# A change to a kernel

A Trainium2 kernel in Tile. Each change is traced through the code before it is run; then its result is given, and at the end why.

## The inputs

From the reference program:

~~~python
D_MODEL = 1024
BATCH = 1
SEQ = 512
DEPTH = 2
CHUNK = 64
N_META = 16
ROPE_THETA = 10000.0
EPS = 1e-6
A_HEADS = 4
A_DK = 128
A_DV = 128
A_CONV = 4
B_HEADS = 4
B_DH = 128
IDX_HEADS = 8
IDX_DIM = 64
TOPK_MAX = 256
TOPK_DIV = 4
Q_BLOCK = 64
D_FF = 2816
FFN_CONV = 3
A_WIDTH = A_HEADS * A_DV
B_WIDTH = B_HEADS * B_DH
IN_SPLITS = (A_HEADS * A_DK, A_HEADS * A_DK, A_WIDTH, A_WIDTH, A_HEADS, A_HEADS,
             B_WIDTH, B_DH, B_DH, IDX_HEADS * IDX_DIM, IDX_DIM, IDX_HEADS)
IN_COLS = sum(IN_SPLITS)
SPLIT_POINTS = tuple(int(c) for c in np.cumsum(IN_SPLITS)[:-1])
kernel_name = "hybrid_gdn_dsa_convffn_meta"
_drawn_inputs = setup_inputs
def setup_inputs(seed: int = 0) -> dict:
    key = jax.random.key(seed)
    ks = jax.random.split(key, 24)
    L, D = DEPTH, D_MODEL
    f32 = jnp.float32
    def nrm(k, shape, scale):
        return jax.random.normal(k, shape, f32) * scale
    def gain(k, shape):
        return 1.0 + nrm(k, shape, 0.02)
    a_init = jax.random.uniform(ks[5], (L, A_HEADS), f32, 1.0, 16.0)
    dt = jnp.exp(jax.random.uniform(ks[6], (L, A_HEADS), f32, math.log(1e-3), math.log(1e-1)))
    return {
        "x": nrm(ks[0], (BATCH, SEQ, D), 1.0),
        "meta_tokens": nrm(ks[1], (N_META, D), 0.5),
        "norm_mix": gain(ks[2], (L, D)),
        "w_in": nrm(ks[3], (L, D, IN_COLS), D ** -0.5),
        "conv_a": nrm(ks[4], (L, A_CONV, 2 * A_HEADS * A_DK + A_WIDTH), 0.5),
        "a_log": jnp.log(a_init),
        "dt_bias": dt + jnp.log(-jnp.expm1(-dt)),
        "a_out_norm": gain(ks[7], (L, A_DV)),
        "q_norm": gain(ks[8], (L, B_DH)),
        "k_norm": gain(ks[9], (L, B_DH)),
        "kidx_norm": gain(ks[10], (L, IDX_DIM)),
        "w_branch_a": nrm(ks[11], (L, A_WIDTH, D), A_WIDTH ** -0.5),
        "w_branch_b": nrm(ks[12], (L, B_WIDTH, D), B_WIDTH ** -0.5),
        "w_gate": nrm(ks[13], (L, D, 2 * D), D ** -0.5),
        "b_gate": nrm(ks[14], (L, 2 * D), 0.1),
        "w_out": nrm(ks[15], (L, D, D), D ** -0.5),
        "norm_ffn": gain(ks[16], (L, D)),
        "w_up": nrm(ks[17], (L, D, 2 * D_FF), D ** -0.5),
        "conv_ffn": nrm(ks[18], (L, FFN_CONV, D_FF), 0.5),
        "w_down": nrm(ks[19], (L, D_FF, D), D_FF ** -0.5),
    }
def setup_inputs(seed=0):
    import zlib
    import numpy as np
    out = dict(_drawn_inputs(seed))
    spreads = {}
    factors = {'a_out_norm': 5.133,
     'q_norm': 8.0,
     'k_norm': 8.0,
     'kidx_norm': 4.836,
     'b_gate': 2.824,
     'norm_ffn': 2.952}
    for name, (base, spread) in spreads.items():
        noise = np.random.default_rng([zlib.crc32(name.encode()), seed]).standard_normal(out[name].shape)
        drawn = base * np.exp(spread * noise) if base else spread * noise
        out[name] = __import__('jax').numpy.asarray(drawn.astype(out[name].dtype))
    for name, factor in factors.items():
        out[name] = (out[name] * factor).astype(out[name].dtype)
    return out
~~~

## The kernel

This version passes the check below. Parts that the changes do not touch are left out, as marked.

~~~python
from contextlib import ExitStack
import numpy as np
import concourse.bacc as bacc
import concourse.bass as bass
import concourse.tile as tile
from concourse import mybir
from concourse.bass_utils import run_bass_kernel_spmd
F32 = mybir.dt.float32
F32R = mybir.dt.float32r
I32 = mybir.dt.int32
AF = mybir.ActivationFunctionType
ALU = mybir.AluOpType
PSUM = bass.MemoryType.PSUM
DRAM = bass.MemoryType.DRAM
L, D, T, NM, SEQ = 2, 1024, 528, 16, 512
KT = D // 128
FF = 2816
FT = FF // 128
EPS = 1e-6
BIG = 1e30
WC = 4
HI = 100000
SEL = -3e38
SP = 5
INV = -2e38
UP = (1, 3, 6, 8, 10, 13)
V_CONVA, V_CONVF, V_BG, V_AON = 0, 48, 114, 130
V_QN, V_KN, V_KI, V_ALOG, V_DT, V_END = 131, 132, 260, 324, 328, 332
C_ID = 0
C_TRI = 128
C_MK = C_TRI + 192
C_LM = C_MK + 128
C_I64 = C_LM + 384
C_M0 = C_I64 + 64
C_END = C_M0 + 144
E_CA, E_SA, E_CI, E_SI = 0, 320, 640, 800
E_TRI = 960
E_TOT = E_TRI + 384
E_SEL = E_TOT + 384
E_END = E_SEL + 384
F_C, F_S, F_END = 0, T, 2 * T
def _rope(dim):
    e = (np.arange(0, dim, 2, dtype=np.float32) / np.float32(dim)).astype(np.float64)
    inv = np.float32(1) / np.power(10000.0, e).astype(np.float32)
    ang = (np.arange(T, dtype=np.float32)[:, None] * inv[None, :]).astype(np.float64)
    return np.cos(ang).astype(np.float32), np.sin(ang).astype(np.float32)
def _tok(t):
    out = np.zeros((128, 5) + t.shape[1:], np.float32)
    out[:, 0] = t[:128]
    for i in range(4):
        out[:, i + 1] = t[NM + 128 * i:NM + 128 * i + 128]
    return out
def _consts():
    c = np.zeros((128, C_END), np.float32)
    e = np.zeros((128, E_END), np.float32)
    p = np.arange(128)
    c[:, C_ID:C_ID + 128] = np.eye(128)
    s, m = p[:, None], p[None, :] % 64
    tri = [(s < 16) & (s <= m), (s < 64) & (s <= m), (s >= 64) & (s - 64 <= m)]
    tot = [(s < 16) & (m >= 0), (s < 64) & (m >= 0), (s >= 64) & (m >= 0)]
    sel = [(s == m) & (m < 16), s == m, s - 64 == m]
    for i in range(3):
        c[:, C_TRI + 64 * i:C_TRI + 64 * i + 64] = tri[i][:, :64]
        e[:, E_TRI + 128 * i:E_TRI + 128 * i + 128] = tri[i]
        e[:, E_TOT + 128 * i:E_TOT + 128 * i + 128] = tot[i]
        e[:, E_SEL + 128 * i:E_SEL + 128 * i + 128] = sel[i]
    r, f = (p % 64)[:, None], np.arange(64)[None, :]
    c[:, C_MK:C_MK + 64] = f < r
    c[:, C_MK + 64:C_MK + 128] = f >= r
    for lv in range(6):
        b = 1 << lv
        c[:, C_LM + 64 * lv:C_LM + 64 * lv + 64] = ((r // (2 * b) == f // (2 * b)) & ((r // b) % 2 == 1)
                                                   & ((f // b) % 2 == 0))
    c[:, C_I64:C_I64 + 64] = r == f
    ca, sa = _rope(128)
    ci, si = _rope(64)
    e[:, E_CA:E_CA + 320] = _tok(ca).reshape(128, -1)
    e[:, E_SA:E_SA + 320] = _tok(sa).reshape(128, -1)
    e[:, E_CI:E_CI + 160] = _tok(ci).reshape(128, -1)
    e[:, E_SI:E_SI + 160] = _tok(si).reshape(128, -1)
    c[:64, C_M0 + NM + 64:C_M0 + 144] = -BIG
    co, so = _rope(128)
    f = np.concatenate([np.concatenate([co.T, co.T], 0), np.concatenate([so.T, -so.T], 0)], 1)
    return c, e, f
AR = 6720
def trunk(tc, a):
    nc = tc.nc
    es = ExitStack()
    with es:
        _trunk(es, tc, nc, a)
def _trunk(es, tc, nc, a):
    pool = lambda n, b, **k: es.enter_context(tc.tile_pool(name=n, bufs=b, **k))
    p1 = pool("p1", 1)
    pw = pool("pw", 2)
    p2 = pool("p2", 2)
    pp = {t: pool("ps_" + t, 2, space=PSUM) for t in "agsx"}
    dr = pool("dr", 1, space=DRAM)
    V, S, G, PE = nc.vector, nc.scalar, nc.gpsimd, nc.tensor
    mul, add, sub, mx, mn = ALU.mult, ALU.add, ALU.subtract, ALU.max, ALU.min
    def sm(shape, name="sm", tag="x"):
        t = pp[tag].tile([128, 512], F32, tag=tag, name=name)
        n = int(np.prod(shape[1:]))
        v = t[:shape[0], :n]
        if len(shape) == 2:
            return v
        names = "abcd"[:len(shape) - 1]
        return v.rearrange("p (%s) -> p %s" % (" ".join(names), " ".join(names)),
                           **{k: s for k, s in zip(names, shape[1:])})
    def acc(tag, n):
        return [pp[tag].tile([128, 512], F32, tag=tag, name="a") for _ in range(n)]
    cst = p1.tile([128, C_END], F32, name="cst")
    gains = p1.tile([128, 16 * L], F32, name="gains")
    hsrc = [a["h0"][:, k, :] for k in range(KT)]
    ident = cst[:, C_ID:C_ID + 128]
    onesr = p1.tile([128, 128], F32R, name="onesr")
    one = p1.tile([128, 1], F32, name="one")
    V.memset(one, 1.0)
    S.activation(onesr, one.to_broadcast([128, 128]), AF.Copy)
    wt = p2.tile([128, T], F32, tag="cv", name="wt", bufs=2)[:, :512]
    V.memset(wt, 0.0)
    wp = sm([128, 512], "wp", "a")
    for i in range(4):
        PE.matmul(wp, wt[:, :128], wt, start=(i == 0), stop=(i == 3))
    def cc(o, n):
        return cst[:, o:o + n]
    vecs = []
    def load_vec(l):
        v = p1.tile([128, V_END], F32, tag="vec", name=f"vec{l}")
        nc.scalar.dma_start(v, a["vec"][l])
        vecs.append(v)
    def rsqrt(y, x, n, E=None):
        E = E or V
        t = p2.tile([128, 16], F32, tag="rt", name="rt", bufs=2)[:y.shape[0], :n]
        if len(y.shape) == 3:
            t = t.rearrange("p (a b) -> p a b", a=y.shape[1])
        E.tensor_scalar(y.bitcast(I32), x.bitcast(I32), -0.5, float(0x5f3759df), op0=mul, op1=add)
        for _ in range(3):
            E.tensor_tensor(t, y, y, op=mul)
            E.scalar_tensor_tensor(t, t, -0.5, x, op0=mul, op1=mul)
            E.scalar_tensor_tensor(y, t, 1.5, y, op0=add, op1=mul)
    class Norm:
        def __init__(self, l, which):
            self.off = 16 * l + 8 * which
            self.x = []
            self.sq = p1.tile([128, T], F32, tag="sqacc", name="sqacc")
        def feed(self, k, hk, t0=0):
            g = gains[:, self.off + k:self.off + k + 1]
            x = p1.tile([128, 2, T], F32R, tag=f"X{k}", name=f"X{k}")
            S.activation(x[:, 0, t0:], hk[:, t0:], AF.Copy, scale=g)
            V.scalar_tensor_tensor(x[:, 1, t0:], hk[:, t0:], g, x[:, 0, t0:].bitcast(F32), op0=mul, op1=sub)
            self.x.append(x)
            if k == 0:
                S.activation(self.sq[:, t0:], hk[:, t0:], AF.Square)
            else:
                t = p2.tile([128, T], F32, tag="th", name="sqt", bufs=2)
                S.activation(t[:, t0:], hk[:, t0:], AF.Square)
                V.tensor_tensor(self.sq[:, t0:], self.sq[:, t0:], t[:, t0:], op=add)
        def stats(self, t0, tag):
            ps = sm([128, 5], "nps", tag)
            st = p1.tile([128, 5], F32, tag="st", name="st", bufs=2)
# ... lines 161 to 165 left out
            ms = p1.tile([128, 5], F32, tag="ms", name="ms", bufs=2)
# ... lines 167 to 170 left out
        def rows(self, after, tag):
            rb = p1.tile([128, T], F32, tag="rb", name="rb")
            b0, b1 = sm([128, 400], "rbp", tag), sm([128, 128], "rbp", tag)
            for i in range(5):
                with tc.issue_after(after[i // 4]):
                    n = NM if i == 0 else 128
                    o = b1 if i == 4 else b0[:, 0 if i == 0 else NM + 128 * (i - 1):][:, :n]
                    PE.matmul(o, self.st[:, i:i + 1].to_broadcast([128, 128]), ident[:, :n], start=True, stop=True)
            with tc.high_priority(HI):
                S.activation(rb[:, :400], b0, AF.Copy)
                S.activation(rb[:, 400:], b1, AF.Copy)
            self.rb = rb
    def weights(src, n):
        return two(stage(src, n), n)
    def stage(src, n):
        w = pw.tile([128, WC * 128], F32, tag="wst", name="wst", bufs=4)[:, :n]
        nc.sync.dma_start(w, src)
        return w
    def two(w, n):
        h = pw.tile([128, WC * 128], F32R, tag="wh", name="wh", bufs=3)[:, :n]
        lo = pw.tile([128, WC * 128], F32R, tag="wl", name="wl", bufs=3)[:, :n]
        with tc.high_priority(HI):
            if len(w.shape) == 3:
                h, lo = [t.rearrange("p (a b) -> p a b", a=w.shape[1]) for t in (h, lo)]
            S.activation(h, w, AF.Copy)
            V.tensor_tensor(lo, w, h.bitcast(F32), op=sub)
        return h, lo
    def spans(t0, halves=False):
        if t0 == NM and not halves:
            return [slice(t0, T)]
        m = (t0 + T) // 4 * 2
        return [slice(t0, m), slice(m, T)]
    def denses(srcs, kts, rhs, t0, tags, halves=False):
# ... lines 204 to 221 left out
    def dense(src, kts, rhs, t0, tag="a", halves=False):
        return denses([src], kts, rhs, t0, [tag], halves)[0]
    def seven(src, ks, ops, sums, X1, X2, C0, C1, C2, first, steps):
        def mm3(o, st, w, c, x):
            for ww, part in ((w[0], 0), (w[0], 1), (w[1], 0)):
                PE.matmul(o, ww[:, c:c + 128], x[:, part], start=st, stop=False, skip_group_check=True)
                st = False
        base, np_ = [0], []
        for k, n in ks:
            np_.append(n)
            base.append(base[-1] + n)
        def run(jobs, w, i, stride, off):
            for o, res, name, blk in jobs:
                for q in range(np_[i]):
                    mm3(o, first(res) if i == 0 and q == 0 else False, w, off * blk + stride * q, ops[base[i] + q][name])
        raw, ss, wa = [], [], []
        def load(i, u):
            k, n = ks[i]
            return stage(src[u][:, k * 128:k * 128 + 256 * n], 256 * n).rearrange("p (q c) -> p q c", q=n)
        def combine(i):
            r = raw[i]
            t12, t34 = [t[:, :256 * np_[i]].rearrange("p (a q c) -> p a q c", a=2, q=np_[i]) for t in sums(i)]
            A = [r[b // 2][:, :, 128 * (b % 2):128 * (b % 2) + 128] for b in range(4)]
            with tc.high_priority(HI):
                V.tensor_tensor(t12[:, 0], A[2], A[3], op=add)
                V.tensor_tensor(t34[:, 0], A[0], A[2], op=sub)
                V.tensor_tensor(t12[:, 1], t12[:, 0], A[0], op=sub)
                V.tensor_tensor(t34[:, 1], A[1], t12[:, 1], op=sub)
            ss.append([t.rearrange("p a q c -> p (a q c)") for t in (t12, t34)])
        top = [load(i, 0) for i in range(2)]
        raw = [[top[i], load(i, 1)] for i in range(2)]
        n = range(len(ks))
        for i in range(2):
            wa.append(two(raw[i][0].rearrange("p q c -> p (q c)"), 256 * np_[i]))
        for i in n:
            if i == 2:
                raw.append([load(2, 0), load(2, 1)])
                wa.append(two(raw[2][0].rearrange("p q c -> p (q c)"), 256 * np_[2]))
            combine(i)
        for i in n:
            run([(X1, "X1", "B11", 0), (C0, 0, "B21", 1)], wa[i], i, 256, 128)
        steps[0]()
        for i in n:
            w = [t.rearrange("p q c -> p (q c)") for t in two(raw[i][1][:, :, 128:], 128 * np_[i])]
            run([(C2, 2, "T4", 0)], w, i, 128, 0)
        for i in n:
            run([(X2, "X2", "T2", 1), (X1, "X1", "T1", 0)], two(ss[i][0], 256 * np_[i]), i, 128, 128 * np_[i])
        steps[1]()
        for i in n:
            run([(C1, 1, "B22", 1), (X2, None, "T3", 0)], two(ss[i][1], 256 * np_[i]), i, 128, 128 * np_[i])
        steps[2]()
    def bc(ap, shape):
        return ap.to_broadcast(shape)
    def layer(l, nm, before=None):
        nonlocal hsrc
        last = l == L - 1
        t0, tq = (NM - 2, 10) if last else (0, 0)
        X = nm.x
        def vc(o, n=1):
            return vecs[l][:, o:o + n]
        Q = lambda i, shape, dt=F32, name=None: p1.tile(shape, dt, tag=f"Q{i}", name=name or f"Q{i}")
        def tokproj(src, cols, tts, banks, before=None, skip=0):
            mms.clear()
            for kk in range(KT):
                if before:
                    before(kk)
                h, lo = weights(src[:, kk * cols:(kk + 1) * cols], cols)
                for w, part in ((h, 0), (h, 1), (lo, 0)):
                    for tt, b in zip(tts, banks):
                        o, c = (0, skip) if tt == 0 else (NM + 128 * (tt - 1), 0)
                        mms.append(PE.matmul(b[:, c:], X[kk][:, part, o:o + 128], w[:, c:],
                                             start=(kk == 0 and w is h and part == 0),
                                             stop=(kk == KT - 1 and w is lo)).ins)
# ... lines 295 to 299 left out
        nm.rows((mms[30], mms[42]), "g")
        st, rb = nm.st, nm.rb
        kq = [Q(i, [128, 8, 4, 64], name=f"kq{i}") for i in range(2)]
        va = Q(2, [128, 2, 8, 2, 64], name="va")
        ar = p1.tile([128, AR], F32, tag="ar", name="ar")
        used = [0]
        def arena(*shape):
            n = int(np.prod(shape))
            o = used[0]
            used[0] += n
            assert used[0] <= AR
            v = ar[:, o:o + n]
            if len(shape) == 1:
                return v
            names = "abcd"[:len(shape)]
            return v.rearrange("p (%s) -> p %s" % (" ".join(names), " ".join(names)), **dict(zip(names, shape)))
# ... lines 316 to 319 left out
        def next_pt():
            npt[0] += 1
            return PT2[npt[0] % 2]
# ... lines 323 to 325 left out
        def aproj(h, ps0=None):
            hh, hp = h // 2, h % 2
            for kind in range(4):
                f = (tq, 0, 0, t0)[kind]
                ps = ps0 if kind == 0 and ps0 else dense(a["w_a"][l, 4 * kind + h], KT, lambda k, part: X[k][:, part], f, "as"[kind % 2])
                cs = p2.tile([128, T + 3], F32, tag="cs", name="cs", bufs=2)
                th = p2.tile([128, T], F32, tag="th", name="th", bufs=2)
                if kind < 3 or f:
                    G.memset(cs[:, :3 + f], 0.0)
                with tc.high_priority(HI):
                    for p, t in ps:
                        V.tensor_tensor(cs[:, 3 + t.start:3 + t.stop], p, rb[:, t], op=mul)
                if kind < 3:
                    cv = p2.tile([128, T], F32, tag="cv", name="cv", bufs=2)
                    cw = V_CONVA + 4 * (4 * kind + h)
                    S.activation(cv, cs[:, 0:T], AF.Copy, scale=vc(cw))
                    for i in range(1, 4):
                        V.scalar_tensor_tensor(cv, cs[:, i:i + T], vc(cw + i), cv, op0=mul, op1=add)
                else:
                    cv = cs[:, 3:3 + T]
                S.activation(th, cv, AF.Tanh, scale=0.5)
                if kind == 3:
                    V.scalar_tensor_tensor(za[:, h], th, 1.0, cv, op0=add, op1=mul)
                else:
                    d0, d1 = ((kq0[:, hp, 3 - hh], kq[hp][:, :, 3 - hh]), (kq0[:, hp, hh], kq[hp][:, :, hh]),
                              (va0[:, hp, hh], va[:, hp, :, hh]))[kind]
                    V.scalar_tensor_tensor(d0[:, :NM], th[:, :NM], 1.0, cv[:, :NM], op0=add, op1=mul)
                    c8 = lambda t: t[:, NM:].rearrange("p (c t) -> p c t", c=8)
                    V.scalar_tensor_tensor(d1, c8(th), 1.0, c8(cv), op0=add, op1=mul)
        aproj(0, ps0)
        ec = Q(9, [128, E_END], name="early")
# ... lines 357 to 366 left out
        ikT = p1.tile([128, 2, SEQ], F32R, tag="ikT", name="ikT")
        iwt = p1.tile([128, 5, 8], F32, tag="iwt", name="iwt")
        ab = p1.tile([128, 5, 8], F32, tag="ab", name="ab")
        ix4 = Q(4, [128, 1536], F32R, name="ix4")
        iqx = ix4[:, :1024].rearrange("p (h a d) -> p h a d", h=8, a=2)
        ss = p1.tile([128, 5, 2], F32, tag="kss", name="kss")
# ... lines 373 to 375 left out
        for tt in range(5):
# ... lines 377 to 381 left out
            jk = p2.tile([128, 128], F32, tag="junk", name="junk", bufs=2)
# ... lines 383 to 389 left out
        kr = p1.tile([128, 5, 2], F32, tag="kr", name="kr")
# ... lines 391 to 393 left out
        def rope_tok(x, y1, y2, c, s):
            sh = list(x.shape)
            c, s = [bc(t[:, :, None, :] if len(t.shape) == 3 else t[:, None, None, :], sh) for t in (c, s)]
            V.tensor_tensor(y1, x, c, op=mul)
            V.tensor_tensor(y2, x, s, op=mul)
            V.tensor_tensor(y1[:, :, 0], y1[:, :, 0], y2[:, :, 1], op=sub)
            V.tensor_tensor(y1[:, :, 1], y1[:, :, 1], y2[:, :, 0], op=add)
        def view(t, o, n, d):
            return t[:, o:o + n * 2 * d].rearrange("p (n a d) -> p n a d", n=n, a=2)
        def knorm(m, r, g):
            V.tensor_tensor(m, m, bc(r, list(m.shape)), op=mul)
            V.tensor_tensor(m, m, bc(g[:, None, :], list(m.shape)), op=mul)
# ... lines 406 to 413 left out
        with tc.issue_after(mms[40]):
            for tt in range(5):
# ... lines 416 to 427 left out
                for u in range(2):
                    PE.transpose(pt[:, u], ip[:, u].rearrange("p a b -> p (a b)").bitcast(F32), ident)
                S.activation(ikT[:, :, 128 * (tt - 1):128 * tt], pt, AF.Copy)
        rq = Q(7, [128, 4, 512], name="rq")
        for i in range(3):
# ... lines 433 to 436 left out
        for i in range(1, 4):
# ... lines 438 to 450 left out
            for h in range(8):
                ps = sm([128, n], "isc")
                for u in range(2):
                    PE.matmul(ps, xT[:, h], ikT[:, u, :n], start=(u == 0), stop=(u == 1))
                rl = next_pt()
                S.activation(rl[:, :n], ps, AF.Relu, scale=float(8 ** -0.5 * 64 ** -0.5))
# ... lines 457 to 466 left out
        sqm = p1.tile([128, 4, NM], F32, tag="sqm", name="sqm")
        qp = sm([128, 4, 4], "qp")
        sqs = []
        def squares(h):
            with tc.issue_after(mms[24]):
                for i in range(4):
                    PE.matmul(qp[:, i, h:h + 1], sqs[h][:, NM + 128 * i:NM + 128 * i + 128], one, start=True, stop=True)
        for h in range(4):
            ps = dense(a["w_bq"][l, h], KT, lambda k, part: X[k][:, part], t0, "sa"[h % 2])
            q = p2.tile([128, T + 3], F32, tag="cs", name="bq", bufs=2)
# ... lines 477 to 481 left out
            sq = p2.tile([128, T], F32, tag="th", name="bqs", bufs=2)
# ... lines 483 to 488 left out
            t2 = p2.tile([128, T], F32, tag="cv", name="bqr", bufs=2)
# ... lines 490 to 495 left out
        qs = p1.tile([128, 4, 4], F32, tag="qs", name="qs")
        qss = p1.tile([128, 4, 4], F32, tag="qss", name="qss")
        s2 = p1.tile([128, 4], F32, tag="s2", name="s2")
        V.scalar_tensor_tensor(s2, st[:, 1:], 1.0 / 128, st[:, 1:], op0=mul, op1=mul)
        V.tensor_tensor(qss, qp, bc(s2[:, :, None], [128, 4, 4]), op=mul)
        V.tensor_scalar(qss, qss, EPS, None, op0=add)
        rsqrt(qs, qss, 16)
        V.scalar_tensor_tensor(qs, qs, 128 ** -0.5, bc(st[:, 1:, None], [128, 4, 4]), op0=mul, op1=mul)
        rbm = bc(rb[:, None, :NM], [128, 4, NM])
        V.tensor_tensor(sqm, sqm, rbm, op=mul)
        V.tensor_tensor(sqm, sqm, rbm, op=mul)
        mq = p1.tile([128, 4, NM], F32, tag="mq", name="mq")
# ... lines 508 to 511 left out
        mqs = p1.tile([64, 1], F32, tag="mqs", name="mqs")
        mqv = p1.tile([64, 1], F32, tag="mqv", name="mqv")
# ... lines 514 to 516 left out
        x = p1.tile([128, 5, 4], F32, tag="sx", name="sx")
        ax = p1.tile([128, 5, 4], F32, tag="sax", name="sax")
        u = p1.tile([128, 5, 4], F32, tag="su", name="su")
        w = p1.tile([128, 5, 4], F32, tag="sw", name="sw")
        lw = p1.tile([128, 5, 4], F32, tag="slw", name="slw")
        gt = p1.tile([128, 5, 4], F32, tag="sg", name="sg")
        be = p1.tile([128, 5, 4], F32, tag="sbe", name="sbe")
        V.tensor_tensor(x, ab[:, :, 0:4], bc(vc(V_DT, 4)[:, None, :], [128, 5, 4]), op=add)
        V.scalar_tensor_tensor(ax, x, -1.0, x, op0=mul, op1=mx)
        S.activation(u, ax, AF.Exp, scale=-1.0)
        V.tensor_scalar(w, u, 1.0, None, op0=add)
        S.activation(lw, w, AF.Ln)
        V.tensor_scalar(ax, w, -1.0, None, op0=add)
        V.tensor_tensor(u, u, ax, op=sub)
        V.reciprocal(w, w)
        V.tensor_tensor(u, u, w, op=mul)
        V.tensor_tensor(lw, lw, u, op=add)
        V.scalar_tensor_tensor(lw, x, 0.0, lw, op0=mx, op1=add)
        ea = p1.tile([128, 4], F32, tag="sea", name="sea")
        S.activation(ea, vc(V_ALOG, 4), AF.Exp)
        V.scalar_tensor_tensor(gt, lw, -1.0, bc(ea[:, None, :], [128, 5, 4]), op0=mul, op1=mul)
        ghl = p1.tile([128, 2, 5, 4], F32R, tag="ghl", name="ghl")
# ... lines 539 to 541 left out
        V.tensor_scalar(be, be, 0.5, 0.5, op0=mul, op1=add)
# ... lines 543 to 549 left out
        dk = p1.tile([128, 3, 9, 2], F32, tag="dk", name="dk")
# ... lines 551 to 557 left out
        egl = p1.tile([128, 9, 4], F32, tag="egl", name="egl")
# ... lines 559 to 561 left out
        ekt = p1.tile([128, 9, 2], F32, tag="ekt", name="ekt")
        V.tensor_tensor(ekt, dk[:, 1], dk[:, 0], op=sub)
        V.tensor_scalar(ekt, ekt, 0.0, None, op0=mn)
# ... lines 565 to 570 left out
        aon = p1.tile([128, 1], F32, tag="aon", name="aon")
# ... lines 572 to 576 left out
        TUW = [[arena(256) for _ in range(2)] for _ in range(3)]
# ... lines 578 to 581 left out
        def part(t, o, names, **k):
            m = int(np.prod(list(k.values())))
            return t[:, o:o + m].rearrange("p (%s) -> p %s" % (names, names), **k)
        flat = lambda t: t.rearrange("p a b -> p (a b)")
        def gdn_pre(tok, tt, chunks, levels):
# ... lines 587 to 593 left out
            ssq = p2.tile([128, 2, g, 2], F32, tag="ssq", name="ssq")
            def tokens(src, name):
                t = sm([128, g, 2, 128], name, "g")
                for c in range(g):
                    for hp in range(2):
                        PE.transpose(t[:, c, hp], flat(src(c, hp)), ident)
                return t
            def sumsq(t, u):
                for c in range(g):
                    for hp in range(2):
                        jk = p2.tile([128, 128], F32, tag="junk", name="junk", bufs=2)
                        S.activation(jk, t[:, c, hp], AF.Square, accum_out=ssq[:, u, c, hp:hp + 1])
# ... lines 606 to 612 left out
            bp = p2.tile([128, g, 2], F32, tag="bp", name="bp")
            V.reciprocal(bp, ssq[:, 0])
            V.scalar_tensor_tensor(bp, bp, 0.25, bet[:, c0:c0 + g], op0=mul, op1=mul)
            sk = p2.tile([128, g, 2], F32, tag="sk", name="sk")
            rsqrt(sk, ssq[:, 0], 2 * g)
            V.tensor_tensor(sk, sk, ssq[:, 0], op=mul)
            R = p1.tile([128, 2, g, 2, 2, 64], F32R, tag="ikT", name="R")
# ... lines 620 to 630 left out
            E = part(gt10, 0, "a b c d", a=2, b=g, c=2, d=64)
# ... lines 632 to 661 left out
            M = part(gt9, 1536 + 256 * (gi % 2), "a b", a=2 * g, b=64)
# ... lines 663 to 668 left out
            U = TUW[1][gi % 2][:, :128 * g].rearrange("p (a b) -> p a b", b=64)
            V.transpose(U, Tm)
            for lv in range(1, levels + 1):
# ... lines 672 to 681 left out
                W = TUW[2][gi % 2][:, :128 * g].rearrange("p (a b) -> p a b", b=64)
# ... lines 683 to 702 left out
        def gdn_scan(n, g, c0, tok, gi, ks, kt_, va4, ub, E1, ssq):
            osb = part(gt9, 1024, "a b c", a=g, b=2, c=128)
            for c in range(g):
                s0 = state[0]
                vv = va4[:, :, c].rearrange("p h a b -> p h (a b)")
                if s0 is not None:
                    pa = sm([128, 4, 128], "scan", "s")
                    for h in range(4):
# ... lines 711 to 716 left out
                s1 = part(gt10, 1024 + 512 * ((c0 + c) % 2), "a b", a=4, b=128)
                if s0 is not None and c0 + c < 8:
                    for h in range(4):
                        S.activation(s1[:, h], s0[:, h], AF.Copy, scale=egl[:, c0 + c, h:h + 1])
# ... lines 721 to 751 left out
        def gdn_out(osb, n, g, c0, tok, gi, ks, kt_, va4, ub, E1, ssq):
            oss = p2.tile([128, g, 2], F32, tag="oss", name="oss")
            for c in range(g):
                for hp in range(2):
                    jk = p2.tile([128, 128], F32, tag="junk", name="junk", bufs=2)
                    S.activation(jk[:, :128], osb[:, c, hp], AF.Square, accum_out=oss[:, c, hp:hp + 1])
            qn = p2.tile([128, g, 2], F32, tag="fq", name="qn")
            V.tensor_scalar(qn, ssq[:, 1], 512 * EPS, None, op0=mul)
            V.scalar_tensor_tensor(oss, oss, 1.0 / 128, qn, op0=mul, op1=add)
            fo = p2.tile([128, g, 2], F32, tag="fo", name="fo")
# ... lines 762 to 767 left out
            for hh in range(2):
                for c in range(g):
                    m = min(n, 64)
                    ts = slice(tok + 64 * c, tok + 64 * c + m)
                    V.scalar_tensor_tensor(za[:, 2 * hh:2 * hh + 2, ts], po[:, c, :, 1 - hh, :m], aon,
                                           za[:, 2 * hh:2 * hh + 2, ts], op0=mul, op1=mul)
        def topk(i):
            sc = masks[i][:, NM:]
            for r in range(16):
                m8 = p2.tile([128, 8], F32, tag="m8", name="m8", bufs=2)
                V.max(m8, sc)
                V.match_replace(sc, m8, sc, SEL)
            V.tensor_scalar(sc, sc, -2.5e38, -BIG, op0=ALU.is_gt, op1=mul)
        oB = Q(5, [128, 4, T], name="oB")
        def attn_meta():
            ps = sm([64, NM], "mlog")
            PE.matmul(ps, mq.rearrange("p h t -> p (h t)"), kT[:, :NM], start=True, stop=True)
            nb = p1.tile([64, 4], F32, tag="mnb", name="mnb")
            V.tensor_reduce(nb[:, 0:1], ps, axis=mybir.AxisListType.X, op=mx, negate=True)
            pm = p1.tile([64, NM], F32, tag="mp", name="mp")
# ... lines 788 to 793 left out
            pts = p1.tile([NM, 64], F32, tag="mpTs", name="mpTs")
# ... lines 795 to 798 left out
        def attn(i):
            n = NM + 128 * (i + 1)
            Pt = Q(7, [128, 4, T], name="Pt")
            mxs = p2.tile([128, 2, 4], F32, tag="mxs", name="mxs")
            nb = p2.tile([128, 4], F32, tag="nb", name="nb")
            sums = p2.tile([128, 4], F32, tag="sums", name="sums")
# ... lines 805 to 848 left out
        hb = p1.tile([128, 16], F32, tag="hb", name="hb")
        G.tensor_scalar(hb, vc(V_BG, 16), 0.5, None, op0=mul)
        def gate(m):
            ps = dense(a["w_gate"][l, m], KT, lambda k, part: X[k][:, part], t0)
            gu = p2.tile([128, T], F32, tag="cv", name="gu", bufs=2)
            gg = p2.tile([128, T], F32, tag="th", name="gg", bufs=2)
            with tc.high_priority(HI):
                for p, t in ps:
                    S.activation(gu[:, t], p, AF.Copy)
                V.tensor_tensor(gu[:, t0:], gu[:, t0:], rb[:, t0:], op=mul)
                S.activation(gg[:, t0:], gu[:, t0:], AF.Tanh, scale=0.5, bias=hb[:, m:m + 1])
            return gg
        tg = []
        for m in range(16):
            gg = gate(m)
            t = dr.tile([128, T], F32, name=f"tg{l}_{m}")
            nc.sync.dma_start(t[:, t0:], gg[:, t0:])
            tg.append(t)
        def split(o, hl):
            for h in range(4):
                S.activation(hl[0][:, h, t0:], o[:, h, t0:], AF.Copy)
                V.tensor_tensor(hl[1][:, h, t0:], o[:, h, t0:], hl[0][:, h, t0:].bitcast(F32), op=sub)
        def reload(m):
            g = p2.tile([128, T], F32, tag="hk", name="gr", bufs=2)
            nc.sync.dma_start(g[:, t0:], tg[m][:, t0:])
            return g
# ... lines 875 to 877 left out
        for m in range(8):
            g = reload(8 + m)
            ps = dense(a["w_br_b"][l, m], 4, lambda k, part: oBs[part][:, k], t0, "x")
            with tc.high_priority(HI):
                for p, t in ps:
                    V.scalar_tensor_tensor(yb[m // 4][:, m % 4, t], g[:, t], 1.0, p, op0=add, op1=mul)
        Y = []
        oAs = [Q(4, [128, 4, T], F32R, name="oAh"), Q(10, [128, 4, T], F32R, name="oAl")]
        split(oA, oAs)
        for m in range(8):
            g = reload(m)
            ps = dense(a["w_br_a"][l, m], 4, lambda k, part: oAs[part][:, k], t0, "agsx"[m % 4])
            y = p2.tile([128, T], F32, tag="cv", name="ya", bufs=2)
            if m % 2 == 0:
                yt = Q((2, 3, 5, 6)[m // 2], [128, 2, 2, T], F32R, name="Y")
            x = yt[:, m % 2]
            for p, t in ps:
                V.scalar_tensor_tensor(y[:, t], g[:, t], 1.0, p, op0=add, op1=mul)
            V.tensor_tensor(y[:, t0:], y[:, t0:], yb[m // 4][:, m % 4, t0:], op=add)
            S.activation(x[:, 0, t0:], y[:, t0:], AF.Copy)
            V.tensor_tensor(x[:, 1, t0:], y[:, t0:], x[:, 0, t0:].bitcast(F32), op=sub)
            Y.append(x)
        nf = Norm(l, 1)
        h1 = []
        nh = (T - t0 + 3) // 4 * 2
        s1, s2 = slice(t0, t0 + nh), slice(T - nh, T)
        xar = p1.tile([128, AR], F32R, tag="ar", name="xar")
        nf.ops, nf.ar = [], xar
        for m0 in range(0, 8, 2):
            hks = []
            for m in range(m0, m0 + 2):
                hk = p2.tile([128, T], F32, tag="hk", name="hk", bufs=2)
                nc.sync.dma_start(hk[:, t0:], hsrc[m][:, t0:])
                hks.append(hk)
            pss = denses([a["w_out"][l, m0 + u] for u in range(2)], KT, lambda k, part: Y[k][:, part], t0,
                         ("ag", "sx")[m0 // 2 % 2])
            for u in range(2):
                hk, m = hks[u], m0 + u
                for p, t in pss[u]:
                    V.scalar_tensor_tensor(hk[:, t], p, 0.5, hk[:, t], op0=mul, op1=add)
                t = dr.tile([128, T], F32, name=f"h{l}_{m}")
                nc.sync.dma_start(t[:, t0:], hk[:, t0:])
                h1.append(t)
                nf.feed(m, hk, t0)
            i = m0 // 2
            xt = xar[:, 2112 * i:] if i < 2 else Q((8, 10)[i - 2], [128, 2112], F32R, name="xq")
            tv = xt[:, :8 * nh].rearrange("p (a b t) -> p a b t", a=4, b=2)
            e, o = hks
            ge, go = [gains[:, nf.off + m0 + u:nf.off + m0 + u + 1] for u in range(2)]
            td = p2.tile([128, T], F32, tag="cv", name="td", bufs=2)
            tt = p2.tile([128, T + 3], F32, tag="cs", name="tt", bufs=2)
            d, f, t3, t2 = td[:, :nh], td[:, nh:2 * nh], tt[:, :nh], tt[:, nh:2 * nh]
            S.activation(f, e[:, s2], AF.Copy, scale=ge)
            V.tensor_tensor(d, e[:, s2], e[:, s1], op=sub)
            V.scalar_tensor_tensor(t3, o[:, s2], go, f, op0=mul, op1=sub)
            V.scalar_tensor_tensor(t2, e[:, s1], ge, t3, op0=mul, op1=add)
            S.activation(tv[:, 0, 0], d, AF.Copy, scale=ge)
            V.scalar_tensor_tensor(tv[:, 0, 1], d, ge, tv[:, 0, 0].bitcast(F32), op0=mul, op1=sub)
            V.scalar_tensor_tensor(f, o[:, s1], go, t2, op0=mul, op1=sub)
            for k, x in ((slice(1, 3), tt[:, :2 * nh].rearrange("p (a t) -> p a t", a=2)), (slice(3, 4), f[:, None])):
                S.activation(tv[:, k, 0], x, AF.Copy)
                V.tensor_tensor(tv[:, k, 1], x, tv[:, k, 0].bitcast(F32), op=sub)
            xe, xo = nf.x[m0:m0 + 2]
            nf.ops.append(dict(B11=xe[:, :, s1], B21=xo[:, :, s1], B22=xo[:, :, s2],
                               T1=tv[:, 0], T3=tv[:, 1], T2=tv[:, 2], T4=tv[:, 3]))
        return nf, h1, t0
    def ffn(l, nf, h1, t0):
        vec = vecs[l]
        last = l == L - 1
        t1 = NM if last else 0
        X = nf.x
        Yf, S7 = [], []
        nh = (T - t1) // 2
        s1, s2 = slice(t1, t1 + nh), slice(t1 + nh, T)
        mh = (T - t0 + 3) // 4 * 2
        z1, z2 = slice(t0, t0 + mh), slice(T - mh, T)
        J0 = FT - 2 * SP
        far = nf.ar
        def extra(p):
            v = lambda t, n: t[:, :2 * n * nh].rearrange("p (a b t) -> p a b t", a=n, b=2)
            if p == 4:
                x6, x7 = [p1.tile([128, 2 * T], F32R, tag=f"X{k}", name=f"FX{k}") for k in (6, 7)]
                return v(x6, 2), v(x7, 1)
            o, e = ((4224, 5280), (0, 1056), (1584, 2640), (3168, 5808))[p]
            return v(far[:, o:], 2), v(far[:, e:], 1)
        def up7(j, cs, uu):
            g = "ga"[j % 2]
            b0, b1 = [sm([128, mh], "a", g) for _ in range(2)]
            b2 = sm([128, mh], "a", "s")
            X1, X2 = [sm([128, mh], "a", "x") for _ in range(2)]
            pu = p1.tile([128, 1024], F32, tag="ikT", name="pu")
            P1, U2, U3 = [pu[:, mh * i:mh * i + mh] for i in range(3)]
            sq = p1.tile([128, 2112], F32, tag="Q9", name="wsum")
            c1, c2 = [cs[:, 2 + z.start:2 + z.stop] for z in (z1, z2)]
            def one():
                S.activation(P1, X1, AF.Copy)
                V.tensor_tensor(c1, b0, P1, op=add)
            def mid():
                V.tensor_tensor(U2, X2, P1, op=add)
                V.tensor_tensor(c2, X1, U2, op=add)
            def end():
                V.tensor_tensor(U3, X2, P1, op=add)
                V.tensor_tensor(c2, c2, b1, op=add)
                V.tensor_tensor(uu[:, z1], b2, U3, op=add)
                V.tensor_tensor(uu[:, z2], X1, U3, op=add)
            seven([a["w_up"][l, 2 * j + u] for u in range(2)], ((0, 2), (4, 2)), nf.ops,
                  lambda i: [sq[:, 1024 * i + 512 * u:1024 * i + 512 * u + 512] for u in range(2)],
                  X1, X2, b0, b1, b2, lambda i: True if i is not None else False, (one, mid, end))
        for j in range(FT):
            if j % 2 == 0:
                yt = p1.tile([128, 4 * T], F32R, tag=f"Q{j // 2}", name=f"F{j // 2}")
            y = yt.rearrange("p (a b t) -> p a b t", a=2, b=2)[:, j % 2]
            ps = None if j in UP else dense(a["w_up"][l, 2 * j], KT, lambda k, part: X[k][:, part], t0, "ga"[j % 2])
            if j == 0:
                nf.stats(t0, "x")
                pu0 = dense(a["w_up"][l, 1], KT, lambda k, part: X[k][:, part], t1, "s")
                nf.rows((mms[12], mms[12]), "x")
            rb = nf.rb
            cs = p2.tile([128, T + 3], F32, tag="cs", name="cs", bufs=2)
            G.memset(cs[:, t0:t0 + 2], 0.0)
            if j in UP:
                uu = p2.tile([128, T], F32, tag="hk", name="uu", bufs=2)
                up7(j, cs, uu)
            if j in UP:
                V.tensor_tensor(cs[:, 2 + t0:2 + T], cs[:, 2 + t0:2 + T], rb[:, t0:], op=mul)
            else:
                for p, t in ps:
                    V.tensor_tensor(cs[:, 2 + t.start:2 + t.stop], p, rb[:, t], op=mul)
            cv = p2.tile([128, T], F32, tag="cv", name="cv", bufs=2)
            cw = V_CONVF + 3 * j
            S.activation(cv[:, t0:], cs[:, t0:T], AF.Copy, scale=vec[:, cw:cw + 1])
            for i in range(1, 3):
                V.scalar_tensor_tensor(cv[:, t0:], cs[:, t0 + i:i + T], vec[:, cw + i:cw + i + 1], cv[:, t0:], op0=mul, op1=add)
            th = p2.tile([128, T], F32, tag="th", name="th", bufs=2)
            S.activation(th[:, t0:], cv[:, t0:], AF.Tanh, scale=0.5)
            V.scalar_tensor_tensor(cv[:, t0:], th[:, t0:], 1.0, cv[:, t0:], op0=add, op1=mul)
            if j in UP:
                V.tensor_tensor(uu[:, t1:], uu[:, t1:], cv[:, t1:], op=mul)
            else:
                ps = pu0 if j == 0 else dense(a["w_up"][l, 2 * j + 1], KT, lambda k, part: X[k][:, part], t1, "sa"[j % 2])
                uu = p2.tile([128, T], F32, tag="hk", name="uu", bufs=2)
                for p, t in ps:
                    V.tensor_tensor(uu[:, t], p, cv[:, t], op=mul)
            if j >= J0:
                ys = yt[:, :8 * nh].rearrange("p (a b t) -> p a b t", a=4, b=2)
                def parts(d, x):
                    S.activation(d[:, :, 0], x, AF.Copy)
                    V.tensor_tensor(d[:, :, 1], x, d[:, :, 0].bitcast(F32), op=sub)
                halves = lambda t: t[:, t1:].rearrange("p (a t) -> p a t", a=2)
                if j % 2 == 0:
                    ue = uu
                    parts(ys[:, 0:1], ue[:, None, s1])
                    t1r = p2.tile([128, T], F32, tag="th", name="t1r", bufs=2)
                    V.tensor_tensor(t1r[:, :nh], ue[:, s2], ue[:, s1], op=sub)
                    parts(ys[:, 3:4], t1r[:, None, :nh])
                else:
                    parts(ys[:, 1:3], halves(uu))
                    V.tensor_tensor(ue[:, s2], uu[:, s2], ue[:, s2], op=sub)
                    V.tensor_tensor(ue[:, s1], ue[:, s2], ue[:, s1], op=add)
                    ye, y4 = extra((j - J0) // 2)
                    parts(ye, halves(ue))
                    V.tensor_tensor(uu[:, s1], uu[:, s1], ue[:, s1], op=sub)
                    parts(y4, uu[:, None, s1])
                    S7.append(dict(B11=ys[:, 0], B21=ys[:, 1], B22=ys[:, 2], T1=ys[:, 3], T2=ye[:, 0], T3=ye[:, 1], T4=y4[:, 0]))
                Yf.append(None)
                continue
            S.activation(y[:, 0, t1:], uu[:, t1:], AF.Copy)
            V.tensor_tensor(y[:, 1, t1:], uu[:, t1:], y[:, 0, t1:].bitcast(F32), op=sub)
            Yf.append(y)
        nn = None if last else Norm(l + 1, 0)
        h2 = []
        seq = [0]
        def bank():
            seq[0] += 1
            return sm([128, 512], "a", "aaggss"[(seq[0] - 1) % 6])
        for m0 in range(0, 8, 2):
            src = [a["w_down"][l, m0 + u] for u in range(2)]
            hks = []
            for u in range(2):
                hk = p2.tile([128, T], F32, tag="hk", name="hk", bufs=2)
                nc.sync.dma_start(hk[:, t1:], h1[m0 + u][:, t1:])
                hks.append(hk)
            wide = last and m0 < 6
            cb = [bank() for _ in range(2 if wide else 4)]
            C = [cb[i // 2][:, nh * (i % 2):nh * (i % 2 + 1)] if wide else cb[i][:, :nh] for i in range(4)]
            X1, X2 = [sm([128, nh], "a", "x") for _ in range(2)]
            begun = set()
            def first(i):
                if i is None or i in ("X1", "X2"):
                    return i is not None
                b = i // 2 if wide else i
                r = b not in begun
                begun.add(b)
                return r
            def strassen():
                tt = p2.tile([128, T], F32, tag="th", name="ts", bufs=2)
                tu = p2.tile([128, T], F32, tag="th", name="tu", bufs=2)
                P1, U4, U3, U2 = tt[:, :nh], tt[:, nh:2 * nh], tu[:, :nh], tu[:, nh:2 * nh]
                def one():
                    S.activation(P1, X1, AF.Copy)
                def mid():
                    V.tensor_tensor(U2, X2, P1, op=add)
                    V.tensor_tensor(U4, X1, U2, op=add)
                def end():
                    V.tensor_tensor(U3, X2, P1, op=add)
                    V.tensor_tensor(U2, X1, U3, op=add)
                def sums(i):
                    if i == 2:
                        t = p1.tile([128, 1024], F32, tag="ikT", name="s5")
                        return t[:, :512], t[:, 512:]
                    return (p2.tile([128, T + 3], F32, tag="cs", name="s12", bufs=2)[:, :512],
                            p2.tile([128, T], F32, tag="cv", name="s34", bufs=2)[:, :512])
                seven(src, [(k, min(2, (FT - k) // 2)) for k in range(J0, FT, 4)], S7, sums, X1, X2, C[0], C[1], C[2], first, (one, mid, end))
                return tt[:, :2 * nh], tu[:, :2 * nh]
            def others(k0):
                kn = min(WC, J0 - k0)
                for u in range(2):
                    w = weights(src[u][:, k0 * 128:(k0 + kn) * 128], kn * 128)
                    for h in range(1 if wide else 2):
                        o = cb[u][:, :2 * nh] if wide else C[2 * u + h]
                        t = slice(t1, T) if wide else (s1, s2)[h]
                        for k in range(kn):
                            for ww, part in ((w[0], 0), (w[0], 1), (w[1], 0)):
                                PE.matmul(o, ww[:, 128 * k:128 * k + 128], Yf[k0 + k][:, part, t],
                                          start=first(2 * u + h) if k == 0 and part == 0 and ww is w[0] else False,
                                          stop=False, skip_group_check=True)
            ks = list(range(0, J0, WC))
            n = len(ks) - 1 if m0 == 0 else 0
            for k0 in ks[:n]:
                others(k0)
            us = strassen()
            tail = last and m0 == 6
            for i, k0 in enumerate(ks[n:]):
                if tail and i == 1:
                    for hk, w in zip(hks, us):
                        V.tensor_tensor(w, w, rb[:, t1:], op=mul)
                        V.scalar_tensor_tensor(hk[:, t1:], w, 0.5, hk[:, t1:], op0=mul, op1=add)
                others(k0)
            for u in range(2):
                hk, m, w = hks[u], m0 + u, us[u]
                if tail:
                    for h, t in enumerate((s1, s2)):
                        x = w[:, nh * h:nh * h + nh]
                        V.tensor_tensor(x, C[2 * u + h], rb[:, t], op=mul)
                        V.scalar_tensor_tensor(hk[:, t], x, 0.5, hk[:, t], op0=mul, op1=add)
                else:
                    if wide:
                        V.tensor_tensor(w, w, cb[u][:, :2 * nh], op=add)
                    else:
                        for h in range(2):
                            x = w[:, nh * h:nh * h + nh]
                            V.tensor_tensor(x, x, C[2 * u + h], op=add)
                    V.tensor_tensor(w, w, rb[:, t1:], op=mul)
                    V.scalar_tensor_tensor(hk[:, t1:], w, 0.5, hk[:, t1:], op0=mul, op1=add)
                if last:
                    for t in (s1, s2) if m == 7 else [slice(NM, T)]:
                        nc.sync.dma_start(a["out"][:, m, t.start - NM:t.stop - NM], hk[:, t])
                else:
                    t = dr.tile([128, T], F32, name=f"g{l}_{m}")
                    nc.sync.dma_start(t, hk)
                    h2.append(t)
                    nn.feed(m, hk)
        return nn, h2
    nc.scalar.dma_start(gains, a["gains"])
    warm = p1.tile([128, 1], F32, name="warm")
    V.memset(warm, 0.0)
    S.activation(warm, warm, AF.Tanh)
    nm = Norm(0, 0)
    def first(k):
        if k == 2:
            nc.scalar.dma_start(cst, a["cst"])
            load_vec(0)
        hk = p1.tile([128, T], F32, tag=f"Q{k}", name="hk")
        nc.sync.dma_start(hk, hsrc[k])
        with tc.high_priority(HI):
            nm.feed(k, hk)
    for l in range(L):
        if l:
            load_vec(l)
        nf, h1, t0 = layer(l, nm, None if l else first)
        nm, hsrc = ffn(l, nf, h1, t0)
def pack(inputs):
    f = lambda n: np.ascontiguousarray(np.asarray(inputs[n]))
    h0 = np.concatenate([f("meta_tokens"), f("x")[0]], 0).T
    out = {"h0": h0.reshape(KT, 128, T).transpose(1, 0, 2)}
    out["cst"], out["early"], out["ropeq"] = _consts()
    def ptok(w):
        return w.reshape(L, KT, 128, -1).transpose(0, 2, 1, 3).reshape(L, 128, -1)
    def pfeat(w):
        k, c = w.shape[1], w.shape[2]
        return w.reshape(L, k // 128, 128, c // 128, 128).transpose(0, 3, 2, 1, 4).reshape(L, c // 128, 128, k)
    w = f("w_in")
    out["w_misc"] = ptok(np.concatenate([w[:, :, 3336:3400], w[:, :, 3400:3408], w[:, :, 2048:2056],
                                         w[:, :, 2568:2696], w[:, :, 2696:2824]], 2))
    out["w_iq"] = ptok(w[:, :, 2824:3336])
    out["w_bq"] = pfeat(w[:, :, 2056:2568])
    out["w_a"] = pfeat(w[:, :, :2048])
    out["w_gate"] = pfeat(f("w_gate"))
    out["w_br_a"] = pfeat(f("w_branch_a"))
    out["w_br_b"] = pfeat(f("w_branch_b"))
    out["w_out"] = pfeat(f("w_out"))
    u = pfeat(f("w_up"))
    out["w_up"] = np.stack([u[:, :FT], u[:, FT:]], 2).reshape(L, 2 * FT, 128, D)
    out["w_down"] = pfeat(f("w_down"))
    vec = np.zeros((L, 128, V_END), np.float32)
    fm = lambda t: t.reshape(L, -1, 128).transpose(0, 2, 1)
    out["gains"] = np.stack([fm(f("norm_mix")), fm(f("norm_ffn"))], 1).transpose(2, 0, 1, 3).reshape(128, 16 * L)
    vec[:, :, V_CONVA:V_CONVA + 48] = f("conv_a").reshape(L, 4, 12, 128).transpose(0, 3, 2, 1).reshape(L, 128, 48)
    vec[:, :, V_CONVF:V_CONVF + 66] = f("conv_ffn").reshape(L, 3, FT, 128).transpose(0, 3, 2, 1).reshape(L, 128, 66)
    vec[:, :, V_BG:V_BG + 16] = fm(f("b_gate"))
    vec[:, :, V_AON] = f("a_out_norm")
    vec[:, :, V_QN] = f("q_norm")
    for o, n in ((V_KN, "k_norm"), (V_KI, "kidx_norm"), (V_ALOG, "a_log"), (V_DT, "dt_bias")):
        t = f(n)
        vec[:, :, o:o + t.shape[1]] = t[:, None, :]
    out["vec"] = vec
    return {k: np.ascontiguousarray(v, dtype=np.float32) for k, v in out.items()}
def kernel(**inputs):
    arrays = pack(inputs)
    nc = bacc.Bacc("TRN2", target_bir_lowering=False, num_devices=1)
    a = {k: nc.dram_tensor(k, v.shape, F32, kind="ExternalInput").ap() for k, v in arrays.items()}
    a["out"] = nc.dram_tensor("out", (128, KT, SEQ), F32, kind="ExternalOutput").ap()
    with tile.TileContext(nc) as tc:
        trunk(tc, a)
    r = run_bass_kernel_spmd(nc, [arrays], core_ids=[0])
    o = np.asarray(r.results[0]["out"])
    return np.ascontiguousarray(o.transpose(2, 1, 0).reshape(1, SEQ, D))
~~~

## The check

Each version is built for the chip and then run in the instruction-level simulator with its race detector on. The run must end, and the outputs must be finite and agree with the reference within bounds. A version can fail by a data race, a semaphore race, a deadlock, NaN or inf, wrong values, a read of memory that it has not written, or a refusal by the build. The simulator fills memory that was never written with NaN and refuses most reads of bytes that still belong to an earlier tile. Tile gives a tile its slot at its first write; tiles of one tag take their slots in the order in which the code first writes them, while other ready work may be reordered; a deadlock over slots is found when the kernel is built.

## Change 1, to the kernel above

~~~diff
--- before.py
+++ after.py
@@ -23,7 +23,7 @@
 SEL = -3e38
 SP = 5
 INV = -2e38
-UP = (1, 3, 6, 8, 10, 13)
+UP = (2, 4, 7, 9, 11, 13)
 V_CONVA, V_CONVF, V_BG, V_AON = 0, 48, 114, 130
 V_QN, V_KN, V_KI, V_ALOG, V_DT, V_END = 131, 132, 260, 324, 328, 332
 C_ID = 0
@@ -998,11 +998,10 @@
             if j in UP:
                 uu = p2.tile([128, T], F32, tag="hk", name="uu", bufs=2)
                 up7(j, cs, uu)
-            if j in UP:
-                V.tensor_tensor(cs[:, 2 + t0:2 + T], cs[:, 2 + t0:2 + T], rb[:, t0:], op=mul)
-            else:
+            if j not in UP:
                 for p, t in ps:
-                    V.tensor_tensor(cs[:, 2 + t.start:2 + t.stop], p, rb[:, t], op=mul)
+                    S.activation(cs[:, 2 + t.start:2 + t.stop], p, AF.Copy)
+            V.tensor_tensor(cs[:, 2 + t0:2 + T], cs[:, 2 + t0:2 + T], rb[:, t0:], op=mul)
             cv = p2.tile([128, T], F32, tag="cv", name="cv", bufs=2)
             cw = V_CONVF + 3 * j
             S.activation(cv[:, t0:], cs[:, t0:T], AF.Copy, scale=vec[:, cw:cw + 1])
@@ -1011,13 +1010,12 @@
             th = p2.tile([128, T], F32, tag="th", name="th", bufs=2)
             S.activation(th[:, t0:], cv[:, t0:], AF.Tanh, scale=0.5)
             V.scalar_tensor_tensor(cv[:, t0:], th[:, t0:], 1.0, cv[:, t0:], op0=add, op1=mul)
-            if j in UP:
-                V.tensor_tensor(uu[:, t1:], uu[:, t1:], cv[:, t1:], op=mul)
-            else:
+            if j not in UP:
                 ps = pu0 if j == 0 else dense(a["w_up"][l, 2 * j + 1], KT, lambda k, part: X[k][:, part], t1, "sa"[j % 2])
                 uu = p2.tile([128, T], F32, tag="hk", name="uu", bufs=2)
                 for p, t in ps:
-                    V.tensor_tensor(uu[:, t], p, cv[:, t], op=mul)
+                    S.activation(uu[:, t], p, AF.Copy)
+            V.tensor_tensor(uu[:, t1:], uu[:, t1:], cv[:, t1:], op=mul)
             if j >= J0:
                 ys = yt[:, :8 * nh].rearrange("p (a b t) -> p a b t", a=4, b=2)
                 def parts(d, x):
@@ -1070,8 +1068,11 @@
                 begun.add(b)
                 return r
             def strassen():
-                tt = p2.tile([128, T], F32, tag="th", name="ts", bufs=2)
-                tu = p2.tile([128, T], F32, tag="th", name="tu", bufs=2)
+                if m0 % 4:
+                    tt = p1.tile([128, 2 * T], F32, tag="ikT", name="tsu")
+                    tt, tu = tt[:, :T], tt[:, T:]
+                else:
+                    tt, tu = [p2.tile([128, T], F32, tag="th", name="tsu", bufs=2) for _ in range(2)]
                 P1, U4, U3, U2 = tt[:, :nh], tt[:, nh:2 * nh], tu[:, :nh], tu[:, nh:2 * nh]
                 def one():
                     S.activation(P1, X1, AF.Copy)
@@ -1083,7 +1084,7 @@
                     V.tensor_tensor(U2, X1, U3, op=add)
                 def sums(i):
                     if i == 2:
-                        t = p1.tile([128, 1024], F32, tag="ikT", name="s5")
+                        t = p1.tile([128, 2 * T], F32, tag="X5", name="s5")
                         return t[:, :512], t[:, 512:]
                     return (p2.tile([128, T + 3], F32, tag="cs", name="s12", bufs=2)[:, :512],
                             p2.tile([128, T], F32, tag="cv", name="s34", bufs=2)[:, :512])
~~~

### Trace

Step 1, the hunks.
- Hunk 1: `UP` becomes (2, 4, 7, 9, 11, 13). This alters which `j` use `up7`, and so tags g/a/s/x in PSUM, `ikT` (`pu`), `Q9` (`wsum`) and `hk`.
- Hunk 2: non-UP `cs` is filled by a ScalarE copy from PSUM, then one VectorE multiply by `rb` in SBUF for every `j`.
- Hunk 3: the same split for `uu` and `cv`.
- Hunk 4: at `m0 % 4` nonzero (m0 = 2, 6), `tt`/`tu` are halves of one `ikT` tile of 2T columns; otherwise they stay two `th` tiles.
- Hunk 5: `s5`, for `i == 2`, moves from tag `ikT` to tag `X5`, shape [128, 2T].

Step 2, `UP`. J0 = 22 - 10 = 12, so only j = 13 is both in UP and at or past J0, as before. j = 2 takes `g = "ga"[0]` = g: b0 and b1 use both g slots, b2 one s slot, X1 and X2 both x slots. j = 1 before it used a twice, and j = 0 used g, s and x, with x for `stats` and `rows`. The earlier tiles are all read by instructions written earlier. At j = 7 the g tag is a, again two slots. Do the `nf.ops` operands survive? ops 0 and 1 lie in `xar` at 0 and 2112, ops 2 and 3 in Q8 and Q10. `yt` first takes Q8 at j = 16, Q9 at j = 18 and Q10 at j = 20, all after j = 13. `extra(0)` overwrites `far` only after the `up7` of j = 13 in code. `up7` itself needs `rb` only after the call, and `nf.rows` ran at j = 0. Nothing here blocks.

Step 3, the `cs` split. With l = 0, t0 = 0, `spans(0)` gives m = 528 // 4 * 2 = 264, hence [0, 264) and [264, 528). The copies cover cs columns 2 to 530, exactly those read by `cs[:, 2 + t0:2 + T]`. With l = 1, t0 = 14, m = 542 // 4 * 2 = 270, giving [14, 270) and [270, 528); the multiply covers 16 to 530. `G.memset(cs[:, t0:t0 + 2], 0.0)` supplies the two columns in front. ScalarE may read PSUM, and the Trainium skill's PSUM page allows any dtype on reads. The UP arm has c1 and c2 written by `up7` over z1 and z2, which together cover [t0, T), and the multiply there is unchanged. In-place operands match element for element, so the result is the same product.

Step 4, the `uu` split. t1 = 0 in layer 0 gives two halves; t1 = 16 in layer 1 gives the single span [16, 528). In both the copy covers `uu[:, t1:]`. For j = 0, `pu0` was formed with t1 as well. `cv[:, t1:]` is written from t0 <= t1. Legal, with every byte written before its read.

Step 5, `tsu` on `ikT`. 2T = 1056 F32 is 4224 bytes, against 4096 for the earlier users, so the slot grows by 128 bytes. At m0 = 2, is anything live in `ikT`? `pu` ended with j = 13, and `s5` no longer uses the tag. P1, U4 lie in columns 0 to 528, U3, U2 in 528 to 1056; nh is 264 or 256, so each half fits. The tile is released once `us` has been read in the final u loop; the next layer's `ikT` comes later. At m0 = 0 and 4 the `th` pair remains; `sqt` from `nn.feed` at u = 0 needs a `th` slot while `tu` is live, but `tt` has had its last read by `V.scalar_tensor_tensor(hk[:, t1:], w, 0.5, ...)`. The slot comes free.

Step 6, `s5` on `X5`. Is `sums(2)` reached? The ks list is k in range(12, 22, 4) = 12, 16, 20 with np 2, 2, 1: three entries, so `combine(2)` calls `sums(2)` for each m0. Only 256 columns of each 512 are used, and the size 1056 F32 equals [128, 2, T], so space is unaffected.

Who else holds X5? `p1` has bufs = 1, so there is one slot. The `Norm.feed` of `nf` put `nf.x[5]` there, read by the up projections and nothing later. At m0 = 0 `s5` takes the slot after those reads; m0 = 2 and m0 = 4 repeat it after the previous `s5` is read by the T1/T2 and T3/B22 weight splits. Fine up to that point.

Step 7, layer 0's `nn`. `nn = None if last else Norm(l + 1, 0)`, so for l = 0 `nn.feed(m, hk)` runs. m0 = 0 feeds X0, X1; m0 = 2 feeds X2, X3; m0 = 4 feeds X4 and X5. The feed of m = 5 first writes a new X5 tile through `S.activation(x[:, 0, t0:], ...)`. Its readers are in layer 1: `X[kk][:, part, ...]` in `tokproj`, then the `dense` calls up to `gate(15)`.

At m0 = 6 `strassen()` calls `sums(2)` again, and `V.tensor_tensor(t12[:, 0], A[2], A[3], op=add)` is the first write of a fourth `s5` on tag X5. First writes of one tag follow code order, so this one comes after `nn.x[5]` and needs that tile's slot, released only when layer 1 has made its last read of it.

Step 8, can layer 1 make that read first? Its `gate` and `dense` calls sum over all KT = 8 of X, so they need X6 and X7. Those are fed at m0 = 6 from `hk`, after `w` (the `us` tiles) is added to the banks. `w` comes from `mid` and `end`, which read X1 and X2, into which `two(ss[i][0], ...)` with i = 2 multiplies the `s5` sums. So `s5` waits for the release of `nn.x[5]`, that release waits for layer 1's matmuls, and these wait for X6 and X7, which wait for `s5`. The cycle closes and no reordering breaks it.

Step 9, was X6/X7 in `extra(4)` open to the same? FX6 and FX7 are last read in the m0 = 6 `strassen`, and `nn.feed(6)` and `nn.feed(7)` follow it in code, so that pair is in order. X5 differs because its feed falls one round earlier. In layer 1 `nn` is None, so the fault lies in layer 0 alone.

Step 10, weighing. The arithmetic, the new PSUM reads and the `ikT` halves hold. The move of `s5` to X5 makes a certain slot cycle at l = 0, m0 = 6, on every schedule, met while the kernel is being built and before any value is computed. The forecast is a deadlock over slots.

Verdict before the run: it deadlocks (chance of passing: 3 in 100).

### Result

The version deadlocked.

~~~text
DeadlockException: Deadlock detected!
Tile ar_11666 (needed by I-11667, InstMemset from kernel.py::323) is waiting for a slot of tag 'ar' (without tag= or offset=, a tile's tag is its name) of pool 'p1' (bufs=1); all of that tag's slots are held by xar_5806.
Tile early_11902 (needed by I-11903, InstDMACopy from kernel.py::357) is waiting for a slot of tag 'Q9' of pool 'p1' (bufs=1); all of that tag's slots are held by F9_9193.
Tile etmp_11904 (needed by I-11905, InstDMACopy from kernel.py::361) is waiting for a slot of tag 'Q10' of pool 'p1' (bufs=1); all of that tag's slots are held by F10_9489.
Tile sqacc_17050 (needed by I-17761, InstMemset from kernel.py::162) is waiting for a slot of tag 'sqacc' (without tag= or offset=, a tile's tag is its name) of pool 'p1' (bufs=1); all of that tag's slots are held by sqacc_9787.
Tile s5_11041 (needed by I-11042, InstTensorTensor from kernel.py::246) is waiting for a slot of tag 'X5' of pool 'p1' (bufs=1); all of that tag's slots are held by X5_10988.
Tile wst_11252 (needed by I-11253, InstDMACopy from kernel.py::187) is waiting for a slot of tag 'wst' (without tag= or offset=, a tile's tag is its name) of pool 'pw' (bufs=4); all of that tag's slots are held by wst_11033, wst_11035, wst_11192, wst_11222.
Tile cs_11820 (needed by I-11822, InstMemset from kernel.py::334) is waiting for a slot of tag 'cs' (without tag= or offset=, a tile's tag is its name) of pool 'p2' (bufs=2); all of that tag's slots are held by cs_11670, cs_11745.
If the tiles on a line above must be live at the same time, raise bufs= for their tag or give some of them another tag.
  line 1201, in kernel: with tile.TileContext(nc) as tc:
~~~

## Trying a fix

Steps 7 and 8 found this fault: s5_11041, in the message's X5 line, is the m0 = 6 tile, and its holder X5_10988 is `nn.x[5]`. A repair must give `s5` a slot outside the Norm tags; `th` and `ikT` can alternate opposite to `tsu`.

~~~diff
--- before.py
+++ after.py
@@ -1085,6 +1085,9 @@
                 def sums(i):
                     if i == 2:
-                        t = p1.tile([128, 2 * T], F32, tag="X5", name="s5")
-                        return t[:, :512], t[:, 512:]
+                        if m0 % 4:
+                            t = p2.tile([128, T], F32, tag="th", name="s5", bufs=2)
+                        else:
+                            t = p1.tile([128, T], F32, tag="ikT", name="s5")
+                        return t[:, :256], t[:, 256:512]
                     return (p2.tile([128, T + 3], F32, tag="cs", name="s12", bufs=2)[:, :512],
                             p2.tile([128, T], F32, tag="cv", name="s34", bufs=2)[:, :512])
~~~

With np = 1 at i = 2, each sum fills 256 columns, so both fit in 528. At m0 = 2 and 6 `s5` needs one `th` slot, freed by the earlier round's `us` reads or `sqt`; at m0 = 4 it needs `ikT`, freed by round 2's reads. None of these waits for a later round, so the cycle is gone. The remaining risk is the 128 bytes by which `tsu` enlarges `ikT`, if the deadlock hid a space limit. Chance of passing: 87 in 100.

The patched version passed the check.

The run confirms that the cycle is gone and that the space holds; the patched version was not run on a chip. The patch cures the fault and leaves hunks 1 to 4 as they are. Of hunk 5 it keeps only that `s5` never shares a tag with the `tsu` of its own round: at m0 = 0 and 4 `s5` is back on `ikT`, and at m0 = 4 it waits for round 2's `tsu`. "must give `s5` a slot outside the Norm tags" is too strong: `feed` itself writes `sqt` to `th`, and with one slot for `X5` only layer 0's m0 = 6 request had to leave that tag.

## Why change 1 failed

The deciding rule comes from the text of the check: tiles of one tag are first written in code order. A one-slot tag therefore cannot pass to a later tile until the earlier one is released. Before the change `s5` sat on `ikT`, whose next tile in layer 1 is written only after the last round, so no request for `s5` stood behind a tile of the next layer.

On a chip. The build stops while the instructions are being ordered, so no program exists and nothing reaches a chip.

The trace in hindsight. The forecast was right and reached the real cause; steps 6 to 8 decided it.

One detail in step 5 is false: at m0 = 0 and 4, "`sqt` from `nn.feed` at u = 0 needs a `th` slot". At m0 = 0 that feed has k = 0 and takes the `S.activation(self.sq[:, t0:], ...)` branch, so no `sqt` tile is made; the words hold for m0 = 4.

Step 2 is also wrong to place all the operands of `nf.ops` in `xar`, Q8 and Q10. Only T1 to T4 lie there; `B11`, `B21` and `B22` are slices of the X tiles, and in `ffn` the first new tile on an X tag comes from `extra(4)` at j = 21, after the last `up7`, so the conclusion stands.

The patched version passes with hunks 1 to 4 unchanged, which supports the verdict of steps 2 to 5 on them together, though no run tested one alone.

To carry over. When a scratch tile moves to a one-slot tag, list every first write of that tag through the last loop trip, including the tiles that the loop makes for the next layer. Check that no such tile is first written before a request for the scratch tile on which its own release depends.
